# A change to a kernel

A Trainium2 kernel in raw Bass. Each change is traced through the code before it is run; then its result is given, and at the end why.

## The inputs

From the reference program:

~~~python
D_MODEL = 1024
BATCH = 1
SEQ = 512
DEPTH = 2
GRID_W = 64
CTX_LEN = 256
EPS = 1e-6
NEG = -1e30
Q_BLOCK = 128
ROPE_DIM = 64
ROPE_THETA = 10000.0
A_HEADS = 8
A_KV_HEADS = 2
A_HEAD_DIM = ROPE_DIM
A_WINDOW = 128
B_HEADS = 4
B_HEAD_DIM = ROPE_DIM
C_HEADS = 4
C_Q_RANK = 256
C_KV_RANK = 128
C_NOPE_DIM = 128
C_ROPE_DIM = ROPE_DIM
C_V_DIM = 128
D_HEADS = 8
D_HEAD_DIM = 64
D_WIN_ROWS = 8
D_WIN_COLS = 16
MIX_EVEN = A_HEADS * A_HEAD_DIM + B_HEADS * 2 * B_HEAD_DIM
MIX_ODD = C_HEADS * C_V_DIM + D_HEADS * D_HEAD_DIM
EVEN_SPLITS = (A_HEADS * A_HEAD_DIM, A_KV_HEADS * A_HEAD_DIM, A_KV_HEADS * A_HEAD_DIM, B_HEADS * 2 * B_HEAD_DIM, B_HEADS * 2 * B_HEAD_DIM, B_HEADS * 2 * B_HEAD_DIM, MIX_EVEN)
ODD_SPLITS = (C_Q_RANK, C_KV_RANK, C_ROPE_DIM, D_HEADS * D_HEAD_DIM, D_HEADS * D_HEAD_DIM, D_HEADS * D_HEAD_DIM, MIX_ODD)
IN_EVEN = sum(EVEN_SPLITS)
IN_ODD = sum(ODD_SPLITS)
HEAD_DIM = 64
LRU_WIDTH = 512
LRU_BLOCKS = 8
LRU_BLOCK = LRU_WIDTH // LRU_BLOCKS
def setup_inputs(seed=0):
    out = dict(first_inputs(seed))
    for name, value in second_inputs(seed + 1).items():
        if name != "x":
            out[name + "_2"] = value
    return out
def setup_inputs(seed=0):
    import zlib
    import numpy as np
    out = dict(_drawn_inputs(seed))
    spreads = {}
    factors = {'ev_norm_g': 6.452,
     'ev_b_ada': 2.707,
     'ev_a_sink': 8.0,
     'ev_b_lambda': 8.0,
     'ev_b_subln_g': 7.434,
     'od_norm_g': 8.0,
     'od_b_ada': 4.064,
     'od_c_q_norm_g': 8.0,
     'od_c_kv_norm_g': 8.0,
     'od_d_rpb': 8.0,
     'l0_norm_mix_2': 3.319,
     'l0_norm_ffn_2': 4.245,
     'l0_mod_b_2': 3.597,
     'l0_conv_b_2': 8.0,
     'l0_lru_ba_2': 8.0,
     'l0_lru_bx_2': 8.0,
     'l0_cmp_pe_k_2': 8.0,
     'l0_cmp_w1_k_2': 4.308,
     'l0_cmp_w2_k_2': 4.307,
     'l1_norm_mix_2': 5.349,
     'l1_norm_ffn_2': 4.345,
     'l1_mod_b_2': 5.687}
    for name, (base, spread) in spreads.items():
        noise = np.random.default_rng([zlib.crc32(name.encode()), seed]).standard_normal(out[name].shape)
        drawn = base * np.exp(spread * noise) if base else spread * noise
        out[name] = jnp.asarray(drawn.astype(out[name].dtype))
    for name, factor in factors.items():
        out[name] = (out[name] * factor).astype(out[name].dtype)
    return out
~~~

## The kernel

This version passes the check below. Parts that the changes do not touch are left out, as marked.

~~~python
from contextlib import ExitStack
import numpy as np
# ... lines 3 to 8 stand in the diff
NEG = -1e30
LOW = -3e38
EPS = 1e-6
LAM_INIT = 0.2
# ... lines 13 to 18 stand in the diff
    at = 0
    for name, n in (("c", 8), ("cc", 8), ("c2", 8), ("ev_g", 8), ("od_g", 8), ("l0m_g", 8), ("l0f_g", 8),
                    ("l1m_g", 8), ("l1f_g", 8), ("subln", 1), ("cq_g", 2), ("ckv_g", 1), ("conv_w", 16),
                    ("conv_b", 4), ("ba", 4), ("bx", 4), ("lam", 4)):
        VEC[name] = (at, n)
        at += n
    return at
# ... lines 26 to 33 stand in the diff
        self.serial = serial
# ... lines 35 to 41 stand in the diff
                self.seen[sem.name] = value
                self.items.append((lambda e, s=sem, v=value: e.wait_ge(s, v)))
    def add(self, fn, after=(), sig=True):
        self.wait(after)
        if self.serial and self.n:
            self.wait([self.now()])
# ... lines 48 to 53 left out
    def now(self):
        return (self.sem, self.n)
    def play(self, eng):
# ... lines 57 to 66 stand in the diff
def ts(q, out, a, s1, s2, op0, op1=None, after=()):
    if op1 is None:
        return q.add(lambda e: e.tensor_scalar(out, a, s1, None, op0), after)
    return q.add(lambda e: e.tensor_scalar(out, a, s1, s2, op0, op1), after)
def stt(q, out, a, s, b, op0, op1, after=()):
    return q.add(lambda e: e.scalar_tensor_tensor(out=out, in0=a, scalar=s, in1=b, op0=op0, op1=op1), after)
def cp(q, out, a, after=()):
    return q.add(lambda e: e.tensor_copy(out, a), after)
def act(q, out, a, func, bias=0.0, scale=1.0, accum=None, after=()):
    if accum is None:
        return q.add(lambda e: e.activation(out, a, func, bias=bias, scale=scale), after)
    return q.add(lambda e: e.activation(out, a, func, bias=bias, scale=scale, accum_out=accum), after)
def ms(q, out, value, after=()):
    return q.add(lambda e: e.memset(out, value), after)
def rec(q, out, a, after=()):
    return q.add(lambda e: e.reciprocal(out, a), after)
def program(nc, A, out_d):
    ctx = ExitStack()
    with ctx:
        def sb(name, n):
# ... lines 87 to 98 stand in the diff
        VC = sb("VC", NVEC)
        SM = sb("SM", 400)
        QZ = sb("QZ", 768)
        PS = ctx.enter_context(nc.psum_tensor("PS", [128, 4096], F32))
        pe, av, dv = (Queue(sem(n)) for n in ("s_pe", "s_act", "s_dve"))
        po = Queue(sem("s_pool"), serial=True)
        sp = Queue(sem("s_sp"))
        def mark():
            return [q.now() for q in (pe, av, dv, po) if q.n]
        dma_count = {}
        def dma(s, out, in_, after=(), q=sp):
# ... lines 110 to 129 left out
        def Xt(t, a=0, b=1024):
# ... lines 131 to 136 stand in the diff
            return GB[:, 6144 + a:6144 + b]
        def bank(i, a=0, b=512):
            return PS[:, i * 512 + a:i * 512 + b]
        bank_free = [[] for _ in range(8)]
        bank_at = [0]
        bank_set = [list(range(8))]
        def next_bank():
            bank_at[0] += 1
            return bank_set[0][bank_at[0] % len(bank_set[0])]
# ... lines 146 to 154 left out
        plan = []
# ... lines 156 to 164 left out
        ring_sem = [sem(f"s_r{i}") for i in range(NRING)]
        ring_tok = {}
        ring_at = [0]
        def ring_load(i, after):
            if i < len(plan):
                name, j, n = plan[i]
                s = i % NRING
                ring_tok[i] = dma(ring_sem[s], RING[:, s * 2048:s * 2048 + n], A[name][j], after)
        def ring_take(name, k):
            i = ring_at[0]
            assert plan[i][0] == name, (plan[i], name)
            ring_at[0] += 1
            s, n = i % NRING, plan[i][2]
            ap = RING[:, s * 2048:s * 2048 + n].rearrange("p (k n) -> p k n", k=k)
# ... lines 179 to 184 stand in the diff
            th, s = small(8), small(8)
# ... lines 186 to 195 left out
        for st in stages:
# ... lines 197 to 199 left out
        for st, (w, c0, cds, g) in stages.items():
# ... lines 201 to 224 left out
        def ada_steps():
            i = 0
            for st, (w, c0, cds, g) in stages.items():
                for grp in range(6):
                    kind, half = grp // 2, grp % 2
                    if st == "od" and kind == 2:
                        cds = ("c",)
# ... lines 232 to 296 left out
        x_at = [list(x_loaded) for _ in range(6)]
        h_t = [None] * 8
        xn_t = {}
        def norm_tile(t, begin):
            w = WK[:, t * 1024:(t + 1) * 1024]
            a = act(av, w, Xt(t), ACT.Square, accum=ssq[:, t:t + 1], after=x_at[t] + begin)
# ... lines 303 to 309 stand in the diff
            for f in range(8):
                last = []
                for gi, cd in enumerate(cds):
                    b = next_bank()
                    tl = tiles[:4] if gi == 0 else tiles[4:]
                    for i, t in enumerate(tl):
# ... lines 316 to 322 stand in the diff
                    else:
                        e = act(av, dst, bank(b, 0, m), ACT.Identity, bias=sh, scale=sc,
# ... lines 325 to 330 stand in the diff
        def proj_fm(W, wt, mt, segs, evac, ks=8, src=Ht, src_t=None):
            src_t = h_t if src_t is None else src_t
            for s0, n in segs:
                b = next_bank()
                for k in range(ks):
                    p = mm(pe, bank(b, 0, n), W[:, k, mt * 128:(mt + 1) * 128], src(k, s0, s0 + n), k == 0,
# ... lines 337 to 342 stand in the diff
                b = next_bank()
                for k in range(ks):
                    p = mm(pe, bank(b, 0, ncol), src(k, t * 128, (t + 1) * 128), W[:, k, c0:c0 + ncol], k == 0,
                           k == ks - 1, after=[wt] + src_t[k] + (bank_free[b] if k == 0 else []), sig=(k == ks - 1))
                bank_free[b] = evac(bank(b, 0, ncol), t, p)
            return pe.now()
# ... lines 349 to 404 left out
        def attention(units, begin):
# ... lines 406 to 417 left out
            def scores(u):
                U = units[u]
# ... lines 420 to 476 left out
            def weigh(u):
                U = units[u]
# ... lines 479 to 500 left out
            def turned(u):
                U = units[u]
# ... lines 503 to 525 left out
            def products(u):
                U = units[u]
# ... lines 528 to 567 left out
        def out_proj(name, tiles, slots, st, y_t, begin, each=None):
            Ws = [ring_take(name, 8) for _ in range(4)]
            n = 0
            for t in tiles:
                slot, cd = slots[0] if t < 4 else slots[1]
                for jj in range(2):
                    b = next_bank()
                    for j in (2 * jj, 2 * jj + 1):
                        W, wt, ci = Ws[j]
                        for k in range(8):
                            p = mm(pe, bank(b, (j % 2) * 256, (j % 2) * 256 + 256), Gt(k, t * 128, (t + 1) * 128),
                                   W[:, k, :], k == 0, k == 7,
                                   after=[wt] + y_t[k] + (bank_free[b] if k == 0 and j % 2 == 0 else []), sig=(k == 7))
                        if t == tiles[-1]:
                            ring_give(ci, [p])
                    i = n % 3
                    n += 1
                    tmp = WK[:, 6144 + i * 512:6144 + (i + 1) * 512]
                    x = Xt(t, jj * 512, jj * 512 + 512)
                    d = tt(dv, tmp, bank(b), GATE[:, slot * 1024 + jj * 512:slot * 1024 + jj * 512 + 512], ALU.mult,
                           after=[p, gate_t[st, cd]] + out_free[i] + begin)
                    a = tt(po, x, x, tmp, ALU.add, after=[d])
                    out_free[i] = [a]
                    bank_free[b] = [d]
                x_at[t] = [a]
                if each is not None:
                    each(t)
            for slot, cd in slots:
                gate_free[slot] = [dv.now()]
# ... lines 597 to 603 stand in the diff
                a = act(av, w, Xt(t), ACT.Square, accum=ssq[:, t:t + 1], after=x_at[t] + begin)
                b = ts(po, rsq[:, t:t + 1], ssq[:, t:t + 1], 1.0 / 1024, EPS, ALU.mult, ALU.add, after=[a])
                b = tt(po, rsq[:, t:t + 1], rsq[:, t:t + 1], mhalf[:, 0:1], ALU.pow, after=[b, mhalf_t])
                x_at[t] = [stt(dv, Xt(t), Xt(t), rsq[:, t:t + 1], gb, ALU.mult, ALU.mult, after=[b, g])]
                if store is not None:
                    stored.append(dma(s_store[t], store[t * 128:(t + 1) * 128, :], Xt(t), after=x_at[t]))
# ... lines 610 to 627 left out
        def col_norm(srcs, n, div):
# ... lines 629 to 631 left out
            for t in range(nt):
                for k, (sq, tok) in enumerate(srcs):
                    p = mm(pe, bank(b, t, t + 1), sq[:, t * 128:(t + 1) * 128], ones[:, 0:1], k == 0,
                           k == len(srcs) - 1, after=[tok] + bank_free[b] + const_t,
                           sig=(t == nt - 1 and k == len(srcs) - 1))
# ... lines 637 to 644 left out
            b = next_bank()
            p = mm(pe, bank(b, 0, n), ones, sq, True, True, after=[d] + bank_free[b], sig=True)
# ... lines 647 to 659 stand in the diff
        for j in range(2):
            W, wt, ci = ring_take("ev_in", 8)
            for m in range(2):
                proj_fm(W, wt, m, ALLT, rope_fm(lambda a, b, t=2 * j + m: qa(t, a, b), log, begin))
                bg_step(3)
            ring_give(ci, [pe.now()])
        W, wt, ci = ring_take("ev_in", 8)
        proj_fm(W, wt, 0, ALLT, rope_fm(ka, log, begin))
        proj_tm(W, wt, 128, 128, range(6), tm_copy(lambda t: Bg(va + t * 128, va + (t + 1) * 128), log, begin))
        ring_give(ci, [pe.now()])
        glog = []
        for j in range(4):
            W, wt, ci = ring_take("ev_in", 8)
            for m in range(2):
# ... lines 674 to 680 stand in the diff
                        heads=[[(col, w, [(None, K(k0, w))]) for col, k0, w in c_pieces] for h in range(2)])
# ... lines 682 to 689 left out
        for t in range(4):
            ob = o_bank()
            for n in range(4):
                lo, hi = max(n - 1, 0), min(n + 1, 3)
# ... lines 694 to 713 left out
                units.append(dict(
# ... lines 715 to 717 left out
                    first=True, last=True, after=ready, obanks=[ob], done=done if n == 3 else None))
            ob = o_bank()
            for n in range(2):
                pv = [(h, z * 128, 128, Bg(va + (4 + z) * 128 + h * 64, va + (4 + z) * 128 + h * 64 + 64),
                       half(bank(ob, n * 128, n * 128 + 128), h)) for h in range(2) for z in range(2)]
                def done(p, t=t, ob=ob):
                    e = stt(dv, Gt(t, 512, 768), bank(ob, 0, 256), 0.5, Gt(t, 512, 768), ALU.mult, ALU.mult,
                            after=[p] + ready)
                    ylog[t].append(e)
                    return [e]
                units.append(dict(
                    **pairs_of(lambda h, t=t, n=n: half(qa(t, 512 + n * 128, 640 + n * 128), h),
# ... lines 730 to 738 stand in the diff
        vb = 6144
        log = []
        for which in (qb, kb):
            for j in range(2):
                W, wt, ci = ring_take("ev_in", 8)
# ... lines 744 to 746 left out
                ring_give(ci, [pe.now()])
        for j in range(2):
            W, wt, ci = ring_take("ev_in", 8)
            proj_tm(W, wt, 0, 256, range(6),
# ... lines 751 to 757 stand in the diff
        def diff_done(t, s0, n, ob):
            def f(p):
                i = h_n[0] % 2
                h_n[0] += 1
                o, sq = H[:, i * 1024:i * 1024 + n], H[:, i * 1024 + 512:i * 1024 + 512 + n]
# ... lines 763 to 779 left out
        for t in range(4):
            for s0, nq, kl in ((0, 4, [(0, 0, 512), (512, 512, 256)]), (512, 2, [(0, 512, 256)])):
                ob = o_bank()
                nk = sum(w for _, _, w in kl)
                for n in range(nq):
# ... lines 785 to 787 left out
                    units.append(dict(
                        **pairs_of(lambda h, t=t, n=n, s0=s0: half(qb(t, s0 + n * 128, s0 + n * 128 + 128), h),
# ... lines 790 to 807 stand in the diff
        sqw = lambda k, a, b: WK[:, 3840 + k * 768 + a:3840 + k * 768 + b]
# ... lines 809 to 814 left out
        W, wt, ci = ring_take("od_in1", 8)
# ... lines 816 to 822 left out
        bank_free[rb] = list(cq_t[1])
        W, wt, ci = ring_take("od_in1", 8)
# ... lines 825 to 836 left out
        W, wt, ci = ring_take("od_qb", 2)
# ... lines 838 to 842 left out
        W, wt, ci = ring_take("od_kvb", 1)
# ... lines 844 to 847 left out
        ring_give(ci, [pe.now()])
        glog = []
        for j in range(4):
            W, wt, ci = ring_take("od_in2", 8)
            for m in range(2):
# ... lines 853 to 859 stand in the diff
        for h in range(4):
            ob = o_bank()
            for n in range(4):
# ... lines 863 to 867 left out
                def done(p, h=h, ob=ob):
                    e = stt(dv, Gt(h, 0, 512), bank(ob), 0.5, Gt(h, 0, 512), ALU.mult, ALU.mult, after=[p] + ready)
                    ylog[h].append(e)
                    return [e]
# ... lines 872 to 880 stand in the diff
        def EX(h):
            return H[:, (h % 6) * 1024:(h % 6) * 1024 + 1024]
        def load_bias(h, begin, r=None):
            r = WK[:, h * 1024:(h + 1) * 1024] if r is None else r
            t = ms(po, r, 0.0, after=begin)
            for z in range(2):
                src = bass.AP(tensor=A["rpb"].tensor, offset=h * 593 + 16, ap=[[1, 64], [31, 15], [1, 64]])
                dst = r[64 * z:64 * z + 64, 64 * z:64 * z + 960].rearrange("p (r c) -> p r c", c=64)
# ... lines 889 to 908 left out
        for j in range(2):
# ... lines 910 to 913 left out
            ring_give(ci, [pe.now()])
        for j in range(2):
            W, wt, ci = ring_take("od_in2", 8)
            proj_tm(W, wt, 0, 256, range(6),
# ... lines 918 to 924 stand in the diff
            place_bias(h, *raws[h], ready)
        ready = ready + [E_t[5]]
        raw_b = Bg(8192, 9216)
        raw_free = [list(ready)]
        units = []
        for t in range(4):
            ob = o_bank()
            for n in range(4):
# ... lines 933 to 943 left out
                units.append(dict(
                    **pairs_of(lambda h, t=t, n=n: half(qd(t, n * 128, n * 128 + 128), h),
                                   lambda k0, w, t=t: kd(t, k0, k0 + w), [(0, 0, 512), (512, 512, 256)]),
                    nk=768, masks=[[(0, 512, EX(2 * t + h)[:, s:s + 512]), (512, 768, zero256)] for h in range(2)],
# ... lines 948 to 954 stand in the diff
        fin1 = final_norm("fin1", begin_o)
# ... lines 956 to 985 stand in the diff
                a = act(av, tmp, pg, ACT.Tanh, scale=0.5, after=[tg] + tmp_free[i] + begin)
                b = stt(dv, tmp, tmp, 1.0, pg, ALU.add, ALU.mult, after=[a])
                c = stt(dv, at(f, 0, 512), tmp, 0.5, pu, ALU.mult, ALU.mult, after=[b, tu] + begin)
                bank_free[bg_g] = [b]
                bank_free[bg_u] = [c]
                tmp_free[i] = [c]
# ... lines 992 to 1011 stand in the diff
                                       ALU.mult, after=[p, gate_t[st, "c2"]] + begin + out_free[b % 3])
                                x = Xt(t, hh * 512, hh * 512 + 512)
                                x_at[t] = [tt(po, x, x, tmp, ALU.add, after=[d])]
                                out_free[b % 3] = list(x_at[t])
# ... lines 1016 to 1030 stand in the diff
        q0 = lambda t, a, b: Bg(4112 + t * 512 + a, 4112 + t * 512 + b)
        ks = lambda s, a, b: Bg(6160 + s * 512 + a, 6160 + s * 512 + b)
# ... lines 1033 to 1132 left out
        for i in range(2):
# ... lines 1134 to 1140 stand in the diff
            b1, b2 = next_bank(), next_bank()
            kv = kc2[i].rearrange("p (g t) -> p g t", g=2)
            for l in range(16):
                p = mm(pe, bank(b1, 0, 62), W[:, l, :], kv[:, :, 2 * l:2 * l + 481:16], l == 0, l == 15,
# ... lines 1145 to 1170 left out
        W, wt, ci = ring_take("l0_in2", 8)
# ... lines 1172 to 1177 left out
        W, wt, ci = ring_take("l0_in3", 8)
# ... lines 1179 to 1183 left out
        W, wt, ci = ring_take("l0_in3", 8)
# ... lines 1185 to 1190 left out
        W, wt, ci = ring_take("l0_in3", 8)
        proj_tm(W, wt, 0, 256, range(4), tm_copy(lambda t: Bg(v0 + t * 256, v0 + (t + 1) * 256), log, begin))
        ring_give(ci, [pe.now()])
        W, wt, ci = ring_take("l0_gts", 8)
        def sig_gate(ps, t, p):
            d = Bg(gts + t * 24, gts + (t + 1) * 24)
            a = act(av, d, ps, ACT.Tanh, scale=0.5, after=[p] + begin)
            log.append(ts(dv, d, d, 0.5, 0.5, ALU.mult, ALU.add, after=[a]))
# ... lines 1199 to 1205 stand in the diff
        for t in range(4):
            ob = o_bank()
            for n in range(4):
# ... lines 1209 to 1213 left out
                for br in range(3):
# ... lines 1215 to 1228 left out
                    units.append(dict(**heads, nk=31 if br == 0 else nk, masks=[m, m], scale=0.125, pv=pv,
# ... lines 1230 to 1248 stand in the diff
        qi = lambda t, a, b: Bg(1024 + t * 512 + a, 1024 + t * 512 + b)
# ... lines 1250 to 1256 left out
        W, wt, ci = ring_take("l1_vw", 8)
# ... lines 1258 to 1264 left out
        W, wt, ci = ring_take("l1_in", 8)
        proj_fm(W, wt, 0, LOC, fm_copy(kk, log, begin))
        proj_fm(W, wt, 1, LOC, fm_copy(ki, log, begin))
        ring_give(ci, [pe.now()])
        for j in range(2):
            W, wt, ci = ring_take("l1_in", 8)
            for m in range(2):
# ... lines 1272 to 1278 stand in the diff
        z = 0
# ... lines 1280 to 1314 left out
        for j in range(4):
            W, wt, ci = ring_take("l1_in", 8)
            for m in range(2):
                t = 2 * j + m
                def evq(ps, s0, n, p, t=t):
# ... lines 1320 to 1326 stand in the diff
        for t in range(8):
            ob = o_bank()
            for n in range(4):
# ... lines 1330 to 1333 left out
                def done(p, t=t, ob=ob):
                    e = ev_copy(Gt(t, 0, 512), bank(ob), [p] + ready)
                    ylog[t].append(e)
                    return [e]
                units.append(dict(**pairs_of(lambda h, t=t, n=n: half(q1(t, n * 128, n * 128 + 128), h),
# ... lines 1339 to 1354 stand in the diff
        def _(eng):
# ... lines 1356 to 1493 left out
~~~

## The check

Each version is built for the chip and then run in the instruction-level simulator with its race detector on. The run must end, and the outputs must be finite and agree with the reference within bounds. A version can fail by a data race, a semaphore race, a deadlock, NaN or inf, wrong values, a read of memory that it has not written, or a refusal by the build. The simulator fills memory that was never written with NaN and refuses most reads of bytes that still belong to an earlier tile.

## Change 1, to the kernel above

~~~diff
--- before.py
+++ after.py
@@ -3,6 +3,7 @@
 import concourse.bass as bass
 from concourse import mybir
 F32 = mybir.dt.float32
+F32R = mybir.dt.float32r
 ALU = mybir.AluOpType
 ACT = mybir.ActivationFunctionType
 AXX = mybir.AxisListType.X
@@ -13,6 +14,7 @@
 NRING = 4
 NADA = 2
 NEARLY = 15
+SPLIT = ("l0_gu", "l0_wd", "l1_gu", "l1_wd")
 GELU_C = 0.7978845608028654
 VEC = {}
 def _vec_layout():
@@ -26,8 +28,6 @@
 NVEC = _vec_layout()
 C_ID, C_ONE, C_COS, C_SIN, C_MA, C_CMP, C_DM, C_ROT, C_VALID = 0, 128, 256, 768, 1280, 1920, 2044, 2108, 2236
 NCONST = 2237
-MARKS = []
-PEQ = [None]
 class Queue:
     def __init__(self, sem, serial=False):
         self.sem = sem
@@ -35,7 +35,6 @@
         self.n = 0
         self.items = []
         self.seen = {}
-        self.mmn = 0
     def wait(self, after):
         for sem, value in after:
             if self.seen.get(sem.name, 0) < value:
@@ -57,10 +56,8 @@
         for item in self.items:
             item(eng)
 def mm(q, out, lhsT, rhs, start, stop, after=(), sig=False):
-    q.mmn = q.mmn + 1
     return q.add(lambda e: e.matmul(out, lhsT, rhs, start=start, stop=stop, skip_group_check=True), after, sig)
 def tr(q, out, in_, ident, after=(), sig=False):
-    q.mmn = q.mmn + 1
     return q.add(lambda e: e.transpose(out, in_, ident), after, sig)
 def tt(q, out, a, b, op, after=()):
     return q.add(lambda e: e.tensor_tensor(out, a, b, op), after)
@@ -87,12 +84,16 @@
             return ctx.enter_context(nc.sbuf_tensor(name, [128, n], F32))
         def sem(name):
             return ctx.enter_context(nc.semaphore(name))
-        X = sb("X", 6144)
-        H = sb("H", 6144)
-        GB = sb("GB", 6144 + 9984)
-        RING = sb("RING", NRING * 2048)
+        def sb2(name, n):
+            base = (nc.sbuf_base + 31) // 32 * 32
+            plain = sb(name, n)
+            return plain, nc.alloc_sbuf_tensor_at(name + "r", [128, n], F32R, offset=base)
+        X, Xr = sb2("X", 6144)
+        H, Hr = sb2("H", 6144)
+        GB, GBr = sb2("GB", 6144 + 9984)
+        RING, RINGr = sb2("RING", NRING * 2048)
         ADA = sb("ADA", NADA * 1024)
-        WK = sb("WK", 7680)
+        WK, WKr = sb2("WK", 7680)
         ACC = sb("ACC", 1024)
         GATE = sb("GATE", 2048)
         CN = sb("CN", NCONST)
@@ -131,6 +132,12 @@
             return X[:, t * 1024 + a:t * 1024 + b]
         def Ht(k, a=0, b=768):
             return H[:, k * 768 + a:k * 768 + b]
+        def Hh(k, a=0, b=512):
+            return Hr[:, k * 512 + a:k * 512 + b]
+        def Hl(k, a=0, b=512, h=Hr, x=Xr):
+            if k < 4:
+                return h[:, 4096 + k * 512 + a:4096 + k * 512 + b]
+            return x[:, 2048 + k * 512 + a:2048 + k * 512 + b]
         def Gt(k, a=0, b=768):
             return GB[:, k * 768 + a:k * 768 + b]
         def Bg(a, b):
@@ -179,6 +186,33 @@
             return ap, ring_tok[i], i
         def ring_give(i, readers):
             ring_load(i + NRING, readers)
+        HI = [GBr[:, 11264:13312], GBr[:, 13312:15360]]
+        hi_free = [[], []]
+        split_of = {}
+        def halves(x, hi, lo, n, after, cut=1):
+            e = []
+            for a in range(0, n, n // cut):
+                z = slice(a, a + n // cut)
+                c = act(av, hi[:, z], x[:, z], ACT.Copy, after=after)
+                e.append(tt(dv, lo[:, z], x[:, z], hi[:, z], ALU.subtract, after=[c]))
+            return e
+        def split_chunk(i, after=()):
+            n, s = plan[i][2], i % NRING
+            w, hi = RING[:, s * 2048:s * 2048 + n], HI[i % 2][:, 0:n]
+            split_of[i] = halves(w, hi, RINGr[:, s * 2048:s * 2048 + n], n, [ring_tok[i]] + hi_free[i % 2] + list(after), 2)
+        def ring_take_split(name, k, after=()):
+            i = ring_at[0]
+            if i not in split_of:
+                split_chunk(i, after)
+            if i + 1 < len(plan) and plan[i + 1][0] in SPLIT and i + 1 not in split_of:
+                split_chunk(i + 1, after)
+            ring_take(name, k)
+            s, n = i % NRING, plan[i][2]
+            hi, lo = HI[i % 2][:, 0:n], RINGr[:, s * 2048:s * 2048 + n]
+            return (*(z.rearrange("p (k n) -> p k n", k=k) for z in (hi, lo)), split_of[i], i)
+        def ring_give_split(i, readers):
+            hi_free[i % 2] = readers
+            ring_give(i, readers)
         cond = {}
         cond_t = {}
         for key in ("c", "cc", "c2"):
@@ -303,7 +337,7 @@
             b = ts(po, rsq[:, t:t + 1], ssq[:, t:t + 1], 1.0 / 1024, EPS, ALU.mult, ALU.add, after=[a])
             b = tt(po, rsq[:, t:t + 1], rsq[:, t:t + 1], mhalf[:, 0:1], ALU.pow, after=[b, mhalf_t])
             xn_t[t] = ts(dv, w, Xt(t), rsq[:, t:t + 1], None, ALU.mult, after=[b])
-        def norm_mod(st, cds, begin):
+        def norm_mod(st, cds, begin, split=False):
             tiles = list(range(4)) + (list(range(4, 6)) if len(cds) > 1 else [])
             xn = xn_t
             n = 0
@@ -316,7 +350,7 @@
                         p = tr(pe, bank(b, i * 128, (i + 1) * 128), WK[:, t * 1024 + f * 128:t * 1024 + (f + 1) * 128],
                                ident, after=[xn[t]] + bank_free[b] + const_t, sig=(i == len(tl) - 1))
                     m = len(tl) * 128
-                    dst = Ht(f, gi * 512, gi * 512 + m)
+                    dst = Hl(f, h=H, x=X) if split else Ht(f, gi * 512, gi * 512 + m)
                     sc, sh = scalev[st, cd][:, f:f + 1], shiftv[st, cd][:, f:f + 1]
                     if n % 2:
                         e = ts(dv, dst, bank(b, 0, m), sc, sh, ALU.mult, ALU.add, after=[p, modt[st, cd]] + begin)
@@ -325,6 +359,8 @@
                                 after=[p, modt[st, cd]] + begin)
                     n += 1
                     bank_free[b] = [e]
+                    if split:
+                        e = halves(dst, Hh(f), Hl(f), 512, [e] + begin)[0]
                     last.append(e)
                 h_t[f] = last
         LOC, ALLT = ((0, 512),), ((0, 512), (512, 256))
@@ -337,6 +373,15 @@
                            k == ks - 1, after=[wt] + src_t[k] + (bank_free[b] if k == 0 else []), sig=(k == ks - 1))
                 bank_free[b] = evac(bank(b, 0, n), s0, n, p)
             return pe.now()
+        def proj_fm_split(Wh, Wl, wt, mt, evac):
+            b = next_bank()
+            c = slice(mt * 128, (mt + 1) * 128)
+            for k in range(8):
+                first = wt + h_t[k] + (bank_free[b] if k == 0 else [])
+                mm(pe, bank(b), Wh[:, k, c], Hh(k), k == 0, False, after=first)
+                mm(pe, bank(b), Wh[:, k, c], Hl(k), False, False)
+                p = mm(pe, bank(b), Wl[:, k, c], Hh(k), False, k == 7, sig=(k == 7))
+            bank_free[b] = evac(bank(b), 0, 512, p)
         def proj_tm(W, wt, c0, ncol, tiles, evac, ks=8, src=Ht, src_t=None):
             src_t = h_t if src_t is None else src_t
             for t in tiles:
@@ -597,7 +642,7 @@
         out_free = [[] for _ in range(3)]
         def final_norm(gname, begin, store=None):
             s_f = sem("s_" + gname)
-            gb = GB[:, 15104:16128]
+            gb = H[:, 0:1024] if store is not None else GB[:, 15104:16128]
             g = dma(s_f, gb, brow(A[gname], 1024), after=begin)
             def tile(t):
                 w = WK[:, t * 1024:(t + 1) * 1024]
@@ -647,13 +692,10 @@
             yield b, p
         allowed["ev"] = True
         bg_until(lambda: vec_done.get("ev"))
-        MARKS.append(("0-"+'begin = mark', [q.n for q in (pe, av, dv, po)]));
         begin = mark()
         for t in range(6):
             norm_tile(t, begin)
-        MARKS.append(("1-"+'norm_mod("ev', [q.n for q in (pe, av, dv, po)]));
         norm_mod("ev", ("c", "cc"), begin)
-        MARKS.append(("2-"+'begin = mark', [q.n for q in (pe, av, dv, po)]));
         begin = mark()
         qa, ka, va = (lambda t, a, b: Bg(t * 768 + a, t * 768 + b)), (lambda a, b: Bg(3072 + a, 3072 + b)), 3840
         log = []
@@ -674,7 +716,6 @@
                 proj_fm(W, wt, m, ALLT, silu_g(lambda a, b, t=2 * j + m: Gt(t, a, b), glog, begin))
                 bg_step(3)
             ring_give(ci, [pe.now()])
-        MARKS.append(("3-"+'ready = mark', [q.n for q in (pe, av, dv, po)]));
         ready = mark()
         def pairs_of(Q, K, c_pieces):
             return dict(q=[Q(0), Q(1)], halves=[0, 1],
@@ -730,9 +771,7 @@
                                    lambda k0, w: ka(k0, k0 + w), [(0, 512, 256)]),
                     nk=256, masks=[None] * 2, scale=0.125, sink=2 * t, pv=pv,
                     first=True, last=True, after=ready, obanks=[ob], done=done if n == 1 else None))
-        MARKS.append(("4-"+'attention(un', [q.n for q in (pe, av, dv, po)]));
         attention(units, ready)
-        MARKS.append(("5-"+'begin = mark', [q.n for q in (pe, av, dv, po)]));
         begin = mark()
         qb = lambda t, a, b: Bg(t * 768 + a, t * 768 + b)
         kb = lambda t, a, b: Bg(3072 + t * 768 + a, 3072 + t * 768 + b)
@@ -751,7 +790,6 @@
                     tm_copy(lambda t, j=j: Bg(vb + t * 512 + j * 256, vb + t * 512 + j * 256 + 256), log, begin))
             bg_step(3)
             ring_give(ci, [pe.now()])
-        MARKS.append(("6-"+'ready = mark', [q.n for q in (pe, av, dv, po)]));
         ready = mark()
         htmp_free = [[], []]
         h_n = [0]
@@ -790,18 +828,13 @@
                                        lambda k0, w, t=t: kb(t, k0, k0 + w), kl),
                         nk=nk, masks=[None] * 2, scale=0.125, pv=pv, diff=True, first=True, last=True,
                         after=ready, obanks=[ob], done=diff_done(t, s0, nq * 128, ob) if n == nq - 1 else None))
-        MARKS.append(("7-"+'attention(un', [q.n for q in (pe, av, dv, po)]));
         attention(units, ready)
         bg_until(lambda: done_stage.get("ev"))
-        MARKS.append(("8-"+'begin = mark', [q.n for q in (pe, av, dv, po)]));
         begin = mark()
-        MARKS.append(("9-"+'out_proj("ev', [q.n for q in (pe, av, dv, po)]));
         out_proj("ev_out", range(6), [(0, "c"), (1, "cc")], "ev", ylog, begin, lambda t: norm_tile(t, begin))
         allowed["od"] = allowed["l0m"] = True
         bg_until(lambda: vec_done.get("od"))
-        MARKS.append(("10-"+'norm_mod("od', [q.n for q in (pe, av, dv, po)]));
         norm_mod("od", ("c", "cc"), begin)
-        MARKS.append(("11-"+'begin = mark', [q.n for q in (pe, av, dv, po)]));
         begin = mark()
         cq = lambda k, a, b: WK[:, 2048 + k * 512 + a:2048 + k * 512 + b]
         ckv = lambda k, a, b: WK[:, 3072 + a:3072 + b]
@@ -853,7 +886,6 @@
                 proj_fm(W, wt, m, LOC, silu_g(lambda a, b, t=2 * j + m: Gt(t, a, b), glog, begin))
                 bg_step(3)
             ring_give(ci, [pe.now()])
-        MARKS.append(("12-"+'ready = mark', [q.n for q in (pe, av, dv, po)]));
         ready = mark()
         ylog = [[] for _ in range(8)]
         units = []
@@ -872,9 +904,7 @@
                 units.append(dict(heads=heads, halves=[h % 2], q=[half(qr(h // 2, n * 128, n * 128 + 128), h % 2)],
                                   nk=768, masks=[None], scale=192.0 ** -0.5, pv=pv, first=True,
                                   last=True, after=ready, obanks=[ob], done=done if n == 3 else None))
-        MARKS.append(("13-"+'attention(un', [q.n for q in (pe, av, dv, po)]));
         attention(units, ready)
-        MARKS.append(("14-"+'begin = mark', [q.n for q in (pe, av, dv, po)]));
         begin = mark()
         s_e = [sem(f"s_e{i}") for i in range(6)]
         E_t = {}
@@ -918,7 +948,6 @@
                     tm_copy(lambda t, j=j: Bg(vd + t * 512 + j * 256, vd + t * 512 + j * 256 + 256), log, begin))
             bg_step(3)
             ring_give(ci, [pe.now()])
-        MARKS.append(("15-"+'ready = mark', [q.n for q in (pe, av, dv, po)]));
         ready = mark()
         zero256 = maskA[:, 128:384]
         for h in range(6):
@@ -948,7 +977,6 @@
                     mask_t=lambda t=t: [E_t[2 * t], E_t[2 * t + 1]], scale=0.125, pv=pv, first=True, last=True,
                     after=ready, obanks=[ob], done=done if n == 3 else None,
                     pre={(1, 0): (lambda: pre(6)), (1, 2): (lambda: pre(7))}.get((t, n))))
-        MARKS.append(("16-"+'attention(un', [q.n for q in (pe, av, dv, po)]));
         attention(units, ready)
         bg_until(lambda: done_stage.get("od"))
         begin_o = mark()
@@ -956,30 +984,27 @@
         def each(t):
             fin1(t)
             norm_tile(t, begin_o)
-        MARKS.append(("17-"+'out_proj("od', [q.n for q in (pe, av, dv, po)]));
         out_proj("od_out", range(4), [(0, "c")], "od", ylog, begin_o, each)
         allowed["l0f"] = True
         def ffn(st, gu, wd, slot, nxt, begin, follow):
-            MARKS.append(("18-"+'norm_mod(st,', [q.n for q in (pe, av, dv, po)]));
-            norm_mod(st, ("c2",), begin)
-            MARKS.append(("19-"+'begin = mark', [q.n for q in (pe, av, dv, po)]));
+            norm_mod(st, ("c2",), begin, split=True)
             begin = mark()
             at = lambda f, a, b: GB[:, f * 512 + a:f * 512 + b]
             a_t = []
             tmp_free = [[], []]
             for f in range(22):
-                W, wt, ci = ring_take(gu, 8)
+                Wh, Wl, wt, ci = ring_take_split(gu, 8, begin)
                 got = {}
                 def keep(z):
                     def g(ps, s0, n, p):
                         got[z] = (ps, p)
                         return []
                     return g
-                proj_fm(W, wt, 0, LOC, keep(0))
+                proj_fm_split(Wh, Wl, wt, 0, keep(0))
                 bg_g = bank_at[0] % 8
-                proj_fm(W, wt, 1, LOC, keep(1))
+                proj_fm_split(Wh, Wl, wt, 1, keep(1))
                 bg_u = bank_at[0] % 8
-                ring_give(ci, [pe.now()])
+                ring_give_split(ci, [pe.now()])
                 (pg, tg), (pu, tu) = got[0], got[1]
                 i = f % 2
                 tmp = WK[:, i * 512:(i + 1) * 512]
@@ -992,20 +1017,35 @@
                 a_t.append(c)
                 bg_step(3)
             bg_until(lambda: done_stage.get(st))
-            MARKS.append(("20-"+'begin = mark', [q.n for q in (pe, av, dv, po)]));
             begin = mark()
             each = follow(begin)
+            AH = [WKr[:, 4096 + i * 1024:4608 + i * 1024] for i in range(2)]
+            AL = [WKr[:, 4608 + i * 1024:5120 + i * 1024] for i in range(2)]
+            ah_free = [[], []]
+            a_split = {}
+            def split_a(z):
+                if z < 44:
+                    f, i = z % 22, z % 2
+                    c = act(av, AH[i], at(f, 0, 512), ACT.Copy, after=[a_t[f]] + ah_free[i] + begin)
+                    a_split[z] = [tt(dv, AL[i], at(f, 0, 512), AH[i], ALU.subtract,
+                                     after=[c])]
+            split_a(0)
             for hh in range(2):
                 for cj in range(6):
                     nf = 4 if cj < 5 else 2
-                    W, wt, ci = ring_take(wd, 4)
+                    Wh, Wl, wt, ci = ring_take_split(wd, 4, begin)
                     for z in range(nf):
                         f = cj * 4 + z
+                        fz = hh * 22 + f
+                        split_a(fz + 1)
+                        ah, al = AH[fz % 2], AL[fz % 2]
                         for t in range(4):
                             b = hh * 4 + t
-                            p = mm(pe, bank(b), at(f, t * 128, t * 128 + 128), W[:, z, :], f == 0, f == 21,
-                                   after=[wt, a_t[f]] + (bank_free[b] if f == 0 else []),
-                                   sig=(t == 3 or f == 21))
+                            c = slice(t * 128, t * 128 + 128)
+                            mm(pe, bank(b), ah[:, c], Wh[:, z, :], f == 0, False,
+                               after=wt + a_split[fz] + (bank_free[b] if f == 0 else []))
+                            mm(pe, bank(b), ah[:, c], Wl[:, z, :], False, False)
+                            p = mm(pe, bank(b), al[:, c], Wh[:, z, :], False, f == 21, sig=(t == 3 or f == 21))
                             if f == 21:
                                 tmp = WK[:, 6144 + b % 3 * 512:6144 + (b % 3 + 1) * 512]
                                 d = tt(dv, tmp, bank(b), GATE[:, slot * 1024 + hh * 512:slot * 1024 + hh * 512 + 512],
@@ -1016,15 +1056,14 @@
                                 bank_free[b] = [d]
                                 if hh:
                                     each(t)
-                    ring_give(ci, [pe.now()])
+                        ah_free[fz % 2] = [p]
+                    ring_give_split(ci, [pe.now()])
             gate_free[slot] = [dv.now()]
             if nxt:
                 allowed[nxt] = True
             return begin
         bg_until(lambda: vec_done.get("l0m"))
-        MARKS.append(("21-"+'norm_mod("l0', [q.n for q in (pe, av, dv, po)]));
         norm_mod("l0m", ("c2",), begin_o)
-        MARKS.append(("22-"+'begin = mark', [q.n for q in (pe, av, dv, po)]));
         begin = mark()
         axp = lambda t, a, b: Bg(t * 516 + a, t * 516 + b)
         xc = lambda t: Bg(2064 + t * 512, 2064 + (t + 1) * 512)
@@ -1134,7 +1173,6 @@
             Ws.append(ring_take("l0_cw1", 16))
         W2, w2t, c2i = ring_take("l0_cw2", 1)
         W2 = W2[:, 0, :]
-        MARKS.append(("23-"+'hz = []', [q.n for q in (pe, av, dv, po)]));
         hz = []
         for i in range(2):
             W, wt, ci = Ws[i]
@@ -1199,7 +1237,6 @@
             return [a]
         proj_tm(W, wt, 0, 24, range(4), sig_gate)
         ring_give(ci, [pe.now()])
-        MARKS.append(("24-"+'ready = mark', [q.n for q in (pe, av, dv, po)]));
         ready = mark()
         causal = maskA[:, 128:640]
         units = []
@@ -1230,19 +1267,15 @@
                                       gate=Bg(g0, g0 + 2), gate_t=ready, valid=(br == 0 and n == 0), first=br == 0,
                                       last=br == 2, after=ready, obanks=[ob],
                                       done=done if (n == 3 and br == 2) else None))
-        MARKS.append(("25-"+'attention(un', [q.n for q in (pe, av, dv, po)]));
         attention(units, ready)
         bg_until(lambda: done_stage.get("l0m"))
         begin_o = mark()
-        MARKS.append(("26-"+'out_proj("l0', [q.n for q in (pe, av, dv, po)]));
         out_proj("l0_out", range(4), [(1, "c2")], "l0m", ylog, begin_o, lambda t: norm_tile(t, begin_o))
         allowed["l1m"] = True
         bg_until(lambda: vec_done.get("l0f"))
         begin_o = ffn("l0f", "l0_gu", "l0_wd", 0, "l1f", begin_o, lambda b: lambda t: norm_tile(t, b))
         bg_until(lambda: vec_done.get("l1m"))
-        MARKS.append(("27-"+'norm_mod("l1', [q.n for q in (pe, av, dv, po)]));
         norm_mod("l1m", ("c2",), begin_o)
-        MARKS.append(("28-"+'begin = mark', [q.n for q in (pe, av, dv, po)]));
         begin = mark()
         kk = lambda a, b: Bg(a, b)
         ki = lambda a, b: Bg(512 + a, 512 + b)
@@ -1272,7 +1305,6 @@
                 proj_fm(W, wt, m, LOC, fm_copy(lambda a, b, t=2 * j + m: qi(t, a, b), log, begin))
                 bg_step(3)
             ring_give(ci, [pe.now()])
-        MARKS.append(("29-"+'idx_t = mark', [q.n for q in (pe, av, dv, po)]));
         idx_t = mark()
         rl_free = [[] for _ in range(4)]
         sc_t = {}
@@ -1320,7 +1352,6 @@
                     return [act(av, q1(t, s0, s0 + n), ps, ACT.Copy, after=[p] + begin)]
                 proj_fm(W, wt, m, LOC, evq)
             ring_give(ci, [pe.now()])
-        MARKS.append(("30-"+'ready = mark', [q.n for q in (pe, av, dv, po)]));
         ready = mark()
         ylog = [[] for _ in range(8)]
         units = []
@@ -1339,16 +1370,13 @@
                                                  lambda k0, w: kk(k0, k0 + w), [(0, 0, nk)]),
                                   nk=nk, masks=[m, m], scale=0.125, pv=pv, first=True, last=True, after=ready,
                                   obanks=[ob], done=done if n == 3 else None))
-        MARKS.append(("31-"+'attention(un', [q.n for q in (pe, av, dv, po)]));
         attention(units, ready)
         bg_until(lambda: done_stage.get("l1m"))
         begin_o = mark()
-        MARKS.append(("32-"+'out_proj("l1', [q.n for q in (pe, av, dv, po)]));
         out_proj("l1_out", range(4), [(1, "c2")], "l1m", ylog, begin_o, lambda t: norm_tile(t, begin_o))
         bg_until(lambda: vec_done.get("l1f"))
         ffn("l1f", "l1_gu", "l1_wd", 0, None, begin_o, lambda b: final_norm("fin2", b, out_d))
         sp.wait(stored)
-        MARKS.append(('end', [q.n for q in (pe, av, dv, po)]))
         assert ring_at[0] == len(plan)
         block = ctx.enter_context(nc.Block())
         @block.sync
~~~

### Trace

1. The diff, hunk by hunk.
   - `F32R` and `SPLIT` are added; `MARKS`, `PEQ` and `mmn` are removed.
   - `sb2` makes F32R views of X, H, GB, RING and WK at the same bytes.
   - `Hh` and `Hl` address the high and low halves of the activations in H and X.
   - `HI`, `halves`, `split_chunk`, `ring_take_split` and `ring_give_split` split weights, using GB 11264:15360 and RING in place.
   - `norm_mod` gains `split`. `proj_fm_split` issues three matmuls per k.
   - `final_norm` puts `gb` in H when it stores.
   - `ffn` uses split weights, plus AH and AL in WK 4096:6144.

2. Removed lines. `MARKS.append` only recorded counts, and `mmn` fed only `mm` and `tr` in the printed lines. No wait or increment goes with them. Whether an omitted line still reads `mmn` or `MARKS` cannot be seen.

3. Aliases. `base = (nc.sbuf_base + 31) // 32 * 32` is taken before `sb`, and the second tensor is placed at `offset=base`. The view holds only if the allocator rounds to 32 bytes. X needs 24576 bytes, H 24576, GB 64512, RING 32768 and WK 30720, all multiples of 32, so consecutive bases stay aligned. The second name adds no bytes by intent. The builder's treatment of it is not printed.

4. Where do the activation halves lie? `Hh(7)` ends at 4096. `Hl(0)` starts at 4096 and `Hl(3)` ends at 6144, so H is exactly full. `Hl(4)` is X 4096:4608 and `Hl(7)` is X 5632:6144. That is X tiles 4 and 5. Is a live tile destroyed? After the `od` norm, every printed loop over X tiles runs over `range(4)`, and both ffn calls use `("c2",)`. Tiles 4 and 5 were last read around `norm_tile` in the `ev` out-projection and the `begin` in use is a mark taken after the `l0m` attention. X tiles 0–3 end at 4096, so they are untouched.

5. `norm_mod` with split, f=0: the evacuation `e` writes F32 to `Hl(0, h=H, x=X)`, waiting on the transpose, `modt` and `begin`. `halves` then runs an ACT copy into `Hh(0)` after `[e] + begin`, and a DVE subtract into `Hl(0)` after `[c]`. The subtract reads and writes the same elements one for one at 4 bytes, with no shifted overlap. f=1 has the DVE evacuation, whose copy again waits on `e`. f=7 does the same in X. `h_t[f]` holds the subtract token, so both halves are complete before a matmul. `bank_free[b] = [e]` covers the only PSUM reader.

6. Are the producers' dtypes sound? Each matmul operand (`Hh`, `Hl`, HI, RINGr, AH, AL) is an F32R access written by an ACT or DVE instruction whose output is that F32R view. `RING` itself arrives by an F32 DMA, but the matmul reads it only after the F32R subtract. Both operands of every matmul are F32R, with 128 stationary and 512 moving columns. The output is one fp32 bank, as the Trainium skill's PSUM page requires. The skill gives no rounding for F32R. If it drops low bits, hi·hi + hi·lo + lo·hi omits only lo·lo; if it does not, lo is zero. Neither gives a large error.

7. HI ranges. `at(21, ...)` ends at 22*512 = 11264, where `HI[0]` starts. `HI[1]` ends at 15360 and overlaps fin1's `gb` at 15104:16128. Does fin1 still read it? fin1 ran on DVE in the `od` out-projection. The first HI writes come with `after=begin`, the mark inside `ffn` after `norm_mod`, so they wait for it. fin2 would have collided live, since HI is in use then; `gb = H[:, 0:1024] if store is not None` moves it. fin2's DMA waits on the second mark in `ffn`, taken after every matmul that read `Hh`; the last one signals through `sig=(k == 7)`. No later printed line in that ffn reads H as activations.

8. Ring loop, gu. Say f=0 has index i. `split_chunk(i)` waits on `ring_tok[i]`, `hi_free[i % 2]` and begin. Two halves of 1024 columns are copied, then subtracted in place. ACT reading the second half and DVE writing the first touch disjoint columns. Then i+1 is split into the other HI. The matmuls of i wait on `wt = split_of[i]`, two DVE tokens, each behind its ACT copy and that copy behind the DMA. At f=1, i+2 goes into `HI[i % 2]`, and `ring_give_split(i, ...)` has set that slot's `hi_free` to the PE token after chunk i. Slot reload i+4 waits on the same PE token. At f=21, i+1 is the first wd chunk, also in `SPLIT`, so its split is reused later by `if i not in split_of`. At the last wd chunk, the next plan entry must be outside `SPLIT` or absent: for l0 the next takes printed are `l1_vw` and `l1_in`.

9. Semaphores and cycles. Can a later DMA's 16 satisfy an earlier ring wait? The reload of a slot is issued after PE, which followed DVE, which followed ACT's wait on the old value. So increments of one slot are ordered with its waits. Each new wait names a token already emitted: `ring_tok[i+1]` was made when chunk i-3 was given. With all waits pointing backwards in emission order, no cycle forms.

10. `proj_fm_split`: the first matmul has `k == 0` as start, the next two False, and only the last at k=7 stops and signals. Waits sit on the first of three in the same PE queue, and they cover `Wl` and `Hl` too. `bg_g = bank_at[0] % 8` reads the counter as before, one `next_bank` per call. The evacuation `keep` returns `[]`, then `bank_free[bg_g] = [b]` is set before `bg_step`. ACT reads `pg` before DVE, ordered by `after=[a]`.

11. wd phase, WK. AH and AL for i=0 are 4096:5120, and for i=1 5120:6144. `norm_tile` and fin2 use t*1024 for t≤3, ending at 4096. `tmp` begins at 6144. All disjoint.

12. wd loop. `split_a(0)` waits on `a_t[0]` and begin. At fz=0, `split_a(1)` fills slot 1, then four t's run three matmuls each after `a_split[0]`; `ah_free[0] = [p]` has t=3, signalled. At fz=1, `split_a(2)` refills slot 0 after that p. At fz=21, `split_a(22)` reads f=0 again; `at` has not been overwritten. At fz=43, `split_a(44)` does nothing. Banks hh*4+t: start only at f=0, with f=21 stopping and signalling for each t. DVE reads bank t while PE moves to t+1, a different bank; the hh=1 pass is on banks 4–7.

13. Leaving ffn: the returned `begin` follows all H and X-low reads, so `norm_mod("l1m", ...)` may rewrite H. The next `begin = mark()` follows the last signalled wd matmul, so later GB and WK writes wait on HI and AH readers. Unseen lines 1250 onward use these marks or not; nothing printed says otherwise.

14. Weighing. No fault is found in the printed lines. The riskiest new access is the in-place low half over a ring slot with its high half in `HI[1]`, closed by `hi_free[i % 2] = readers` and the begin passed to `split_chunk`. Residual risk lies in the builder's handling of the aliased F32R tensors and in numerical bounds. The forecast is a pass.

Verdict before the run: it passes the check (chance of passing: 82 in 100).

### Result

The version passed the check.

## Why change 1 passed

A near version was refused by the build:

~~~text
AssertionError: SBUF tensor Xr_49 offset=16481 not aligned to 32
  line 1558, in kernel: program(nc, aps, out)
  line 96, in program: X, Xr = sb2("X", 6144)
  line 95, in sb2: return plain, nc.alloc_sbuf_tensor_at(name + "r", [128, n], F32R, offset=base)
~~~

From that version to this one (the hunks that bear on the fault; 22 others are left out):

~~~diff
--- before.py
+++ after.py
@@ -91,5 +86,5 @@
             return ctx.enter_context(nc.semaphore(name))
         def sb2(name, n):
-            base = nc.sbuf_base
+            base = (nc.sbuf_base + 31) // 32 * 32
             plain = sb(name, n)
             return plain, nc.alloc_sbuf_tensor_at(name + "r", [128, n], F32R, offset=base)
~~~

The place that could break first is the F32R view in `sb2`. `alloc_sbuf_tensor_at` puts it at a chosen offset, and it must cover the same bytes as the plain tensor. The near version passed the raw `nc.sbuf_base`; the build stopped at the first call, `sb2("X", 6144)`, with "offset=16481 not aligned to 32". 16481 is 515 × 32 + 1. The new line `(nc.sbuf_base + 31) // 32 * 32` gives 16512. The rule comes from the message.

Rounding would not be enough if `sb(name, n)` placed the plain tensor elsewhere. The allocator is not printed, but right values make it likely that it rounds up the same way. The sizes of X, H, GB, RING, ADA and WK are all multiples of 32 bytes, so later bases stay aligned. No other difference between the two versions is printed; 22 hunks are left out as not bearing on the fault.

The remaining risks close in code. `[ring_tok[i]] + hi_free[i % 2]` orders a new high half after the DMA and after the old matmuls. `ah_free[fz % 2] = [p]` guards AH and AL. `gb = H[:, 0:1024] if store is not None` keeps fin2's gain row off `HI[1]`, whose columns 13312:15360 overlap 15104:16128. Columns 4096:6144 of X, taken by `Hl(4)` to `Hl(7)`, belong to tiles 4 and 5, which the four-tile stages no longer use.

On a chip. No chip run of this version is shown, and a pass in the simulator leaves that open.

The trace in hindsight. Step 3 reached the decisive place: it named the rounded base and the condition "The view holds only if the allocator rounds to 32 bytes". It did not foresee that an unrounded base is refused. Steps 7, 8 and 12 closed the reuse of the buffers. 

The pass settles, for the simulator, the doubts in steps 3, 6 and 14 about the builder's treatment of the overlaid tensors and the numerical bounds. How F32R rounds is still not shown. Step 2 on omitted readers of `MARKS` and `mmn`, and step 13 on the lines after the ffn, rested on left-out code; the pass shows nothing there broke.

To carry over. When a second tensor is placed by offset over an allocated one, check that the offset meets the builder's 32-byte alignment and equals the first tensor's real start; then check the ordering of each reuse through either name.
